# Hybrid layer: modulated norm, attention, depthwise convolution, gated convolutional feed-forward

A Trainium2 kernel in raw Bass, and a series of changes to it. Each change is traced through the code, then its result is given.

The sync engine streams weight tiles into six `raw` slots. Modulation tiles feed the tensor engine directly, while each other tile is split by the scalar engine into `w_hi` and by the vector engine, with gpsimd taking some columns, into `w_lo`, each in three slots. `product` issues three matmuls per call from the high and low parts into one of eight PSUM banks. The vector engine runs the 124 convolution taps, group-norm centring and scaling, bias and gating; the scalar engine runs the activations, and gpsimd fills the relative-bias rows and squares the centred convolution output. The attention heads run in a software pipeline, with group norm, gates and output projection interleaved on the tensor engine. Counting semaphores order the engines: each wait names how many completions of a producer must have landed.

## The inputs

The reference program's inputs, by name, type and shape:

~~~text
x: float32 [1, 256, 1024]
c: float32 [1, 1024]
rel_bias: float32 [8, 32]
ada_w: float32 [1, 1024, 6144]
ada_b: float32 [1, 6144]
norm1_g: float32 [1, 1024]
w_in: float32 [1, 1024, 2560]
q_norm_g: float32 [1, 64]
k_norm_g: float32 [1, 64]
conv_dw_w: float32 [1, 31, 512]
conv_dw_b: float32 [1, 512]
conv_norm_g: float32 [1, 512]
conv_norm_b: float32 [1, 512]
w_out: float32 [1, 1024, 1024]
norm2_g: float32 [1, 1024]
w_up: float32 [1, 1024, 5632]
ffn_dw_w: float32 [1, 3, 5632]
ffn_dw_b: float32 [1, 5632]
w_down: float32 [1, 2816, 1024]
~~~

## The kernel

This version passes the check below. Parts that the changes do not touch are left out, as marked.

~~~python
import math
from contextlib import ExitStack
import numpy as np
import concourse.bass as bass
from concourse import mybir
D_MODEL, SEQ = 1024, 256
HEADS, HEAD_DIM = 8, 64
CONV_TAPS, FFN_TAPS = 31, 3
FFN_HIDDEN = 2816
N_BUCKETS, MAX_DISTANCE = 32, 1024
EPS, NEG = 1e-6, -1e30
P = 128
KT = D_MODEL // P
ST = SEQ // P
CT = D_MODEL // 2 // P
FT = FFN_HIDDEN // P
SLOT = 2048
ADA_GROUPS = [(0, 1, 2, 3), (4, 5, 10, 11), (6, 7, 8, 9)]
UP_DOWN = [("up", 0), ("up", 1)]
for _i in range(FT // 2):
    if _i + 1 < FT // 2:
        UP_DOWN += [("up", 2 * _i + 2), ("up", 2 * _i + 3)]
    UP_DOWN += [("down", _i)]
ADA_AFTER = {("conv", 2): 1, ("conv", 3): 1, ("qk", 0): 1, ("qk", 1): 1, ("qk", 2): 1, ("qk", 3): 2}
ADA_AT_HEAD = (2, 2, 1)
SHARED_K = 3
FIRST = 2
STREAM = [("ada", 0), ("conv", 0), ("ada", 1), ("ada", 2), ("conv", 1),
# ... lines 29 to 31 left out
    if _s not in STREAM:
        STREAM.append(_s)
    for _ in range(ADA_AFTER.get(_s, 0)):
        STREAM.append(("ada", _ada))
        _ada += 1
ADA_LATE = range(_ada, 3 * KT)
STREAM += [("ada", n) for n in ADA_LATE] + [("out", j) for j in range(4)] + UP_DOWN
OUT_TILES = [0, 1, 4, 5, 6, 7, 2, 3]
SPLIT = [x for x in STREAM if x[0] != "ada"]
POOL_LOW = range(3, 10)
AT = {x: n for n, x in enumerate(STREAM)}
SP_AT = {x: m for m, x in enumerate(SPLIT)}
RAW, PARTS = 6, 3
PIECE = SLOT // 4
POOL_FROM = 1280
COLS = {}
_at = 0
for _name, _n in [("c", KT), ("norm1_g", KT), ("norm2_g", KT), ("sh1_b", KT), ("sc1_b", KT), ("sh2_b", KT),
                  ("sc2_b", KT), ("conv_w", CT * CONV_TAPS), ("conv_b", CT), ("gn_g", CT), ("gn_b", CT),
                  ("ffn_w", 2 * FT * FFN_TAPS), ("ffn_b", 2 * FT), ("q_g", 1), ("k_g", 1)]:
    COLS[_name] = (_at, _n)
    _at += _n
N_COLS = _at
TAPS = [(t, i) for p in (0, 2) for i in range(CONV_TAPS) for t in (p, p + 1)]
PAIR_TAPS = (len(TAPS) // 2, len(TAPS))
CONV_BANK = (7, 3)
# ... lines 58 to 65 left out
def hymba_layer(nc, stream, x_t, x_rows, cols_in, ada_b_gates, rel_bias, out):
    f32, f32r = mybir.dt.float32, mybir.dt.float32r
    ALU, ACT = mybir.AluOpType, mybir.ActivationFunctionType
    toeplitz_rows = nc.dram_tensor("toeplitz_rows", [HEADS, 384], f32, kind="Internal").ap()
    ctx = ExitStack()
    with ctx:
        def sb(name, shape, dt=f32):
            return ctx.enter_context(nc.sbuf_tensor(name, shape, dt))
        def sem(name):
            return ctx.enter_context(nc.semaphore(name))
        bank = [ctx.enter_context(nc.psum_tensor(f"bank{i}", [P, 512], f32)) for i in range(8)]
# ... lines 77 to 134 left out
        spare = sb("spare", [P, 2])
        raw_ready = [sem(f"raw_ready{i}") for i in range(RAW)]
        cols_ready, xt_left, xt_right, xr_ready = (sem(s) for s in ("cols_ready", "xt_left", "xt_right", "xr_ready"))
        gates_b_ready, table_ready = sem("gates_b_ready"), sem("table_ready")
        rows_filled, rows_stored, bias_ready = sem("rows_filled"), sem("rows_stored"), sem("bias_ready")
        norm1_copied, norm1_turned, norm1_read, norm1_scale = (
            sem(s) for s in ("norm1_copied", "norm1_turned", "norm1_read", "norm1_scale"))
        pool_step, ones_ready, consts_ready = sem("pool_step"), sem("ones_ready"), sem("consts_ready")
        ada_used, w_used = sem("ada_used"), sem("w_used")
        lo_rest = sem("lo_rest")
        hi_piece, lo_piece = sem("hi_piece"), sem("lo_piece")
        hi_done, lo_done = sem("hi_done"), sem("lo_done")
        silu_c_ready, xsq_left, xsq_right, ssq_ready, rms_ready = (
            sem(s) for s in ("silu_c_ready", "xsq_left", "xsq_right", "ssq_ready", "rms_ready"))
        mod_done, mod_rows_ready, mod_cols_ready = sem("mod_done"), sem("mod_rows_ready"), sem("mod_cols_ready")
        mod_cols_read = sem("mod_cols_read")
        gate_bc, gate_ready, gate2_ready = sem("gate_bc"), sem("gate_ready"), sem("gate2_ready")
        xn_full, xn_hi, xn_lo, xn_lo_pool = (sem(s) for s in ("xn_full", "xn_hi", "xn_lo", "xn_lo_pool"))
        sig_ready, glu_ready = sem("sig_ready"), sem("glu_ready")
# ... lines 154 to 169 left out
        def col(name, i=0):
            a, _ = COLS[name]
            return cols[:, a + i:a + i + 1]
        def cols_of(name):
            a, n = COLS[name]
            return cols[:, a:a + n]
        def slot(kind, i):
            return raw[:, AT[kind, i] % RAW, :]
        def arrived(eng, kind, i):
            n = AT[kind, i]
            eng.wait_ge(raw_ready[n % RAW], 16 * (n // RAW + 1))
        def parts(m):
            return w_hi[:, m % PARTS, :], w_lo[:, m % PARTS, :]
        def conv_sum(j):
            return bank[CONV_BANK[j // 2]][:, (j % 2) * SEQ:(j % 2) * SEQ + SEQ]
        POOL_LOWS = 5
        ROWS = [(0, P, P), (P, 384, 0)]
        GN_BANK = (6, 5)
        OUT_BANK = 4
        HIGH_AT_HEAD = {0: SP_AT["out", 0], 2: SP_AT["out", 1], 4: SP_AT["out", 2], 5: SP_AT["out", 3], 6: SP_AT["up", 0]}
        LOW_AT_HEAD = {1: SP_AT["out", 0], 4: SP_AT["out", 1], 5: SP_AT["out", 2], 6: SP_AT["out", 3], 7: SP_AT["up", 0]}
        block = ctx.enter_context(nc.Block())
        @block.sync
        def _(sp):
            sp.dma_start(xt[:, 0:KT // 2, :], x_t[:, 0:KT // 2, :]).then_inc(xt_left, 16)
            sp.dma_start(xt[:, KT // 2:, :], x_t[:, KT // 2:, :]).then_inc(xt_right, 16)
            sp.dma_start(cols[:, :], cols_in).then_inc(cols_ready, 16)
            for n, (kind, i) in enumerate(STREAM):
                if n >= RAW:
                    k0, i0 = STREAM[n - RAW]
                    if k0 == "ada":
                        sp.wait_ge(ada_used, i0 + 1)
                    else:
                        sp.wait_ge(lo_done, SP_AT[k0, i0] + 1)
                        if SP_AT[k0, i0] in POOL_LOW:
                            sp.wait_ge(lo_rest, POOL_LOW.index(SP_AT[k0, i0]) + 1)
                sp.dma_start(raw[:, n % RAW, :], stream[n]).then_inc(raw_ready[n % RAW], 16)
                if (kind, i) == ("v", 1):
                    sp.wait_ge(rows_stored, 16)
                    sp.dma_start(bias[:, :, :], bass.AP(toeplitz_rows.tensor, 0, [[1, P], [384, HEADS], [1, SEQ]])
                                 ).then_inc(bias_ready, 16)
                if (kind, i) == ("qk", 3):
                    sp.dma_start(gates_b[:, :], ada_b_gates).then_inc(gates_b_ready, 16)
                if (kind, i) == ("up", 0):
                    sp.dma_start(xr[:, :, :], x_rows).then_inc(xr_ready, 16)
            for i in range(2 * ST - 1):
                sp.wait_ge(out_ready, i + 1)
                sp.dma_start(out[i // 2, :, (i % 2) * 512:(i % 2) * 512 + 512], out_rows[:, i, :]).then_inc(stored, 16)
            sp.wait_ge(out_left, 1)
            sp.dma_start(out[ST - 1, :, 512:768], out_rows[:, 2 * ST - 1, 0:256]).then_inc(stored, 16)
            sp.wait_ge(stored, 16 * (2 * ST + 1))
        @block.gpsimd
        def _(pool):
            step = [0]
            def chained(ins):
                step[0] += 1
                ins.then_inc(pool_step, 1)
                pool.wait_ge(pool_step, step[0])
            chained(nc.gpsimd.memset(eps[:, :], EPS))
            nc.gpsimd.memset(ones[:, :], 1.0).then_inc(ones_ready, 1)
            pool.dma_start(table[:, :], rel_bias).then_inc(table_ready, 16)
            chained(nc.gpsimd.memset(half_mean[:, :], 0.0))
            chained(nc.gpsimd.memset(glu[:, :, 0:CONV_TAPS - 1], 0.0))
# ... lines 233 to 248 left out
            buckets = bucket_ranges()
            pool.wait_ge(table_ready, 16)
            nc.gpsimd.memset(bias_rows[:, 0:P - 1], NEG).then_inc(rows_filled, 1)
            nc.gpsimd.memset(bias_rows[:, 383:384], NEG).then_inc(rows_filled, 1)
            def fill_rows(some):
                for b, lo, hi in some:
                    n = hi - lo + 1
                    nc.gpsimd.tensor_copy(bias_rows[:, P - 1 + lo:P + hi],
                                          table[:, b:b + 1].to_broadcast([HEADS, n])).then_inc(rows_filled, 1)
            for k in range(POOL_LOWS):
                if 1 <= k <= 3:
                    fill_rows(buckets[9 * (k - 1):9 * k])
                pool.wait_ge(xn_full, k + 1)
                pool.wait_ge(xn_hi, k + 1)
                nc.gpsimd.tensor_tensor(act_lo[:, k, :], xmod[:, k, :], act_hi[:, k, :].bitcast(f32),
                                        ALU.subtract).then_inc(xn_lo_pool, 1)
            fill_rows(buckets[27:])
            pool.wait_ge(rows_filled, 2 + len(buckets))
            pool.dma_start(toeplitz_rows, bias_rows[:, :]).then_inc(rows_stored, 16)
            for m in POOL_LOW:
                pool.wait_ge(hi_done, m + 1)
                arrived(pool, *SPLIT[m])
                pool.wait_ge(w_used, m - PARTS + 1)
                nc.gpsimd.tensor_tensor(w_lo[:, m % PARTS, POOL_FROM:], slot(*SPLIT[m])[:, POOL_FROM:],
                                        w_hi[:, m % PARTS, POOL_FROM:].bitcast(f32), ALU.subtract).then_inc(lo_rest, 1)
            for g in range(2):
                pool.wait_ge(gn_centred, g + 1)
                nc.gpsimd.tensor_tensor(xmod[:, 2 * g:2 * g + 2, :], conv[:, 2 * g:2 * g + 2, :],
                                        conv[:, 2 * g:2 * g + 2, :], ALU.mult).then_inc(gn_sq, 1)
            pool.wait_ge(xr_ready, 16)
            for t in range(ST):
                pool.wait_ge(x2_part, 2 * t + 1)
                nc.gpsimd.tensor_tensor(xr[:, t, 0:512], xr[:, t, 0:512], tmp[:, 2 * t, :], ALU.add).then_inc(x2_left, 1)
            for k in range(1, KT, 2):
                pool.wait_ge(xn2_hi, k + 1)
                nc.gpsimd.tensor_tensor(act_lo[:, k, :], xt[:, k, :], act_hi[:, k, :].bitcast(f32),
                                        ALU.subtract).then_inc(xn2_lo_pool, 1)
            pool.wait_ge(out_part, 2 * ST)
            nc.gpsimd.tensor_tensor(out_rows[:, 2 * ST - 1, 0:256], xr[:, ST - 1, 512:768], tmp[:, 1, 0:256],
                                    ALU.add).then_inc(out_left, 1)
        @block.scalar
        def _(act):
            def split_hi(m):
                if m >= len(SPLIT):
                    return
                arrived(act, *SPLIT[m])
                if m >= PARTS:
                    act.wait_ge(w_used, m - PARTS + 1)
                nc.scalar.activation(w_hi[:, m % PARTS, :], slot(*SPLIT[m]), ACT.Copy).then_inc(hi_done, 1)
            act.wait_ge(ones_ready, 1)
            nc.scalar.activation(spare[:, 0:1], eps[:, :], ACT.Silu)
# ... lines 300 to 304 left out
            def copy_rows(k):
                act.wait_ge(ada_used, k + 1)
                if k >= 2:
                    act.wait_ge(norm1_turned, k - 1)
                nc.scalar.activation(mod_rows[:, (k % 2) * 2 * P:(k % 2 + 1) * 2 * P], bank[2 + k % 2][:, 0:2 * P],
                                     ACT.Copy).then_inc(norm1_copied, 1)
            act.wait_ge(ssq_ready, 1)
            nc.scalar.activation(rms[:, :], bank[7][:, 0:SEQ], ACT.Sqrt, scale=1.0 / D_MODEL,
                                 bias=eps[:, :]).then_inc(rms_ready, 1)
            def xn_high(k):
                act.wait_ge(xhat_ready, k + 1)
                act.wait_ge(norm1_scale, k + 1)
                nc.scalar.activation(act_hi[:, k, :], xt[:, k, :], ACT.Identity, scale=scale[:, 0, k:k + 1],
                                     bias=shift[:, 0, k:k + 1]).then_inc(xn_hi, 1)
            def split_hi_first(m):
                arrived(act, *SPLIT[m])
                nc.scalar.activation(w_hi[:, m, 0:PIECE], slot(*SPLIT[m])[:, 0:PIECE], ACT.Copy).then_inc(hi_piece, 1)
                nc.scalar.activation(w_hi[:, m, PIECE:], slot(*SPLIT[m])[:, PIECE:], ACT.Copy).then_inc(hi_done, 1)
            copy_rows(0)
            split_hi_first(0)
# ... lines 325 to 332 left out
            def conv_gate(j):
                act.wait_ge(w_used, SP_AT["conv", j] + 1)
                if j >= 2:
                    act.wait_ge(glu_ready, j - 1)
                nc.scalar.activation(glu_gate[:, j % 2, :], bank[j % 2][:, 0:SEQ], ACT.Sigmoid).then_inc(sig_ready, 1)
            def qk_raw_out(j):
                act.wait_ge(w_used, SP_AT["qk", j] + 1)
                nc.scalar.activation(qk[:, j, :], bank[j % 2][:, :], ACT.Copy).then_inc(qk_raw, 1)
                if j >= 2:
                    act.wait_ge(qk_ssq, j - 1)
                nc.scalar.activation(qk_sq[:, j % 2, :], bank[j % 2][:, :], ACT.Square).then_inc(qk_sq_ready, 1)
            def after(m):
                kind, i = SPLIT[m]
                if kind == "conv":
                    conv_gate(i)
                elif kind == "qk":
                    qk_raw_out(i)
                    if i == CT - 1:
                        act.wait_ge(qk_ssq, CT)
                        nc.scalar.activation(qk_stat[:, :], bank[6][:, 0:ST * 16], ACT.Sqrt, scale=1.0 / HEAD_DIM,
                                             bias=eps[:, :]).then_inc(qk_std, 1)
            for m in range(SP_AT["v", 1] + 1):
                if m >= 1:
                    after(m - 1)
                if 1 <= m <= SP_AT["v", 1] - 2:
                    split_hi(m + 2)
            def exps(h):
                for t, (a, b, _) in enumerate(ROWS):
                    n = 2 * h + t
                    act.wait_ge(peaked, h + 1)
                    nc.scalar.activation(prob[:, h % 3, a:b], prob[:, h % 3, a:b], ACT.Exp, bias=npeak[:, n:n + 1],
                                         accum_out=total[:, n:n + 1]).then_inc(exped, 1)
            def turn_copy(h):
                act.wait_ge(turned, h + 1)
                if h >= 2:
                    act.wait_ge(attended, h - 1)
                nc.scalar.activation(prob_t[:, h % 2, :], bank[2][:, 0:384], ACT.Copy).then_inc(turned_copied, 1)
            def att_hi_part(j):
                act.wait_ge(attended, 2 * j + 2)
                nc.scalar.activation(act_hi[:, j, :], bank[3][:, 0:SEQ], ACT.Copy).then_inc(att_hi, 1)
            def gn_deviation():
                act.wait_ge(gn_ssq, 1)
                nc.scalar.activation(gn_stat[:, :], bank[6][:, 0:ST * 8], ACT.Sqrt, scale=1.0 / 64,
                                     bias=eps[:, :]).then_inc(gn_std, 1)
            def gn_swish():
                for j in range(CT):
                    act.wait_ge(gn_scaled, j + 1)
                    nc.scalar.activation(xmod[:, CT + j, :], conv[:, j, :], ACT.Silu, bias=col("gn_b", j)).then_inc(gn_silu, 1)
            nc.scalar.activation(half2[:, 0:1], eps[:, :], ACT.Exp)
            act.wait_ge(w_used, SP_AT["v", 1] + 1)
            for t in range(ST):
                nc.scalar.activation(v[:, t, :], bank[4 + t][:, :], ACT.Copy).then_inc(v_ready, 1)
            exps(0)
            for h in range(HEADS):
                if h % 2 == 0 and h >= 2:
                    att_hi_part(h // 2 - 1)
                if h + 1 < HEADS:
                    exps(h + 1)
                turn_copy(h)
                if h == 1:
                    gn_deviation()
                if h == 4:
                    gn_swish()
                if h in HIGH_AT_HEAD:
                    split_hi(HIGH_AT_HEAD[h])
            att_hi_part(CT - 1)
            nc.scalar.activation(half2[:, 0:1], eps[:, :], ACT.Sqrt)
            split_hi(SP_AT["up", 1])
            for i in range(2 * ST):
                t = i // 2
                if i == 2 * ST - 1:
                    act.wait_ge(x2_half, t + 1)
# ... lines 405 to 407 left out
                    break
                act.wait_ge(x2_right if i % 2 else x2_left, i // 2 + 1)
                nc.scalar.activation(xmod[:, 2 * i:2 * i + 2, :].rearrange("p a b -> p (a b)"),
                                     xr[:, i // 2, (i % 2) * 512:(i % 2) * 512 + 512], ACT.Square,
# ... lines 412 to 421 left out
            for n in range(2):
                act.wait_ge(gate_bc, n + 3)
                nc.scalar.activation(gate[:, 1, n * 512:n * 512 + 512], bank[4 + n][:, :], ACT.Copy).then_inc(gate2_ready, 1)
            for k in range(KT):
                act.wait_ge(x2_turned, k - k % 2 + 2)
                nc.scalar.activation(xt[:, k, :], bank[k // 2][:, (k % 2) * SEQ:(k % 2) * SEQ + SEQ], ACT.Identity,
                                     scale=scale[:, 1, k:k + 1], bias=shift[:, 1, k:k + 1]).then_inc(xn2_full, 1)
            split_hi(SP_AT["up", 2])
            def tap_two(t):
# ... lines 431 to 437 left out
            def gate_silu(t):
                act.wait_ge(tap0, 2 * t + 2)
                nc.scalar.activation(silu_g[:, t % 2, :], ug[:, t % 2, 1, :], ACT.Silu).then_inc(gated, 1)
            def hid_high(t):
                act.wait_ge(hidden, t + 1)
                if t >= 4:
                    act.wait_ge(w_used, SP_AT["down", t // 2 - 2] + 1)
                nc.scalar.activation(hid_hi[:, t % 4, :], hid[:, t % 2, :], ACT.Copy).then_inc(hid_hi_ready, 1)
            m0 = SP_AT["up", 0]
            for m in range(m0, len(SPLIT)):
# ... lines 448 to 457 left out
        @block.vector
        def _(dve):
            def split_lo(m):
                if m >= len(SPLIT):
                    return
                dve.wait_ge(hi_done, m + 1)
                arrived(dve, *SPLIT[m])
                if m >= PARTS:
                    dve.wait_ge(w_used, m - PARTS + 1)
                cut = slice(0, POOL_FROM if m in POOL_LOW else SLOT)
                nc.vector.tensor_tensor(w_lo[:, m % PARTS, cut], slot(*SPLIT[m])[:, cut],
                                        w_hi[:, m % PARTS, cut].bitcast(f32), ALU.subtract).then_inc(lo_done, 1)
            dve.wait_ge(xt_right, 16)
            nc.vector.tensor_tensor(xmod[:, KT // 2:, :], xt[:, KT // 2:, :], xt[:, KT // 2:, :], ALU.mult).then_inc(xsq_right, 1)
            dve.wait_ge(rms_ready, 1)
            nc.vector.reciprocal(rinv[:, :], rms[:, :]).then_inc(rinv_ready, 1)
            dve.wait_ge(rinv_ready, 1)
            dve.wait_ge(xt_left, 16)
            dve.wait_ge(cols_ready, 16)
            nc.vector.tensor_scalar(q_gain[:, :], col("q_g"), HEAD_DIM ** -0.5, None, ALU.mult)
            def split_lo_first(m):
                arrived(dve, *SPLIT[m])
                dve.wait_ge(hi_piece, m + 1)
                nc.vector.tensor_tensor(w_lo[:, m, 0:PIECE], slot(*SPLIT[m])[:, 0:PIECE], w_hi[:, m, 0:PIECE].bitcast(f32),
                                        ALU.subtract).then_inc(lo_piece, 1)
                dve.wait_ge(hi_done, m + 1)
                nc.vector.tensor_tensor(w_lo[:, m, PIECE:], slot(*SPLIT[m])[:, PIECE:], w_hi[:, m, PIECE:].bitcast(f32),
                                        ALU.subtract).then_inc(lo_done, 1)
            def xn_low(k):
                dve.wait_ge(xn_full, k + 1)
                dve.wait_ge(xn_hi, k + 1)
                nc.vector.tensor_tensor(act_lo[:, k, :], xmod[:, k, :], act_hi[:, k, :].bitcast(f32),
                                        ALU.subtract).then_inc(xn_lo, 1)
            def norm1_columns(k):
                dve.wait_ge(norm1_turned, k + 1)
                columns = bank[6 + k % 2]
                nc.vector.tensor_tensor(shift[:, 0, k:k + 1], columns[:, 2 * k:2 * k + 1], col("sh1_b", k), ALU.add)
                nc.vector.tensor_tensor(scale[:, 0, k:k + 1], columns[:, 2 * k + 1:2 * k + 2], col("sc1_b", k),
                                        ALU.add).then_inc(norm1_read, 1)
                dve.wait_ge(norm1_read, k + 1)
                nc.vector.scalar_tensor_tensor(scale[:, 0, k:k + 1], scale[:, 0, k:k + 1], 1.0, col("norm1_g", k), ALU.add,
                                               ALU.mult).then_inc(norm1_scale, 1)
                dve.wait_ge(norm1_scale, k + 1)
            def mod_rows_out():
                dve.wait_ge(mod_done, 2)
                nc.vector.tensor_copy(mod_rows[:, :], bank[7][:, :]).then_inc(mod_rows_ready, 1)
            def norm2_columns():
                dve.wait_ge(mod_cols_ready, 1)
                turned_rows = bank[4][:, :].rearrange("p (j q r) -> p q j r", j=4, q=4)
                nc.vector.tensor_tensor(shift[:, 1, :].rearrange("p (q j) -> p q j", q=2), turned_rows[:, 0:2, :, 0],
                                        cols_of("sh2_b").rearrange("p (q j) -> p q j", q=2), ALU.add)
                nc.vector.tensor_tensor(scale[:, 1, :].rearrange("p (q j) -> p q j", q=2), turned_rows[:, 2:4, :, 0],
                                        cols_of("sc2_b").rearrange("p (q j) -> p q j", q=2), ALU.add).then_inc(mod_cols_read, 1)
                dve.wait_ge(mod_cols_read, 1)
                nc.vector.scalar_tensor_tensor(scale[:, 1, :], scale[:, 1, :], 1.0, cols_of("norm2_g"), ALU.add,
                                               ALU.mult).then_inc(mod_cols_read, 1)
                dve.wait_ge(mod_cols_read, 2)
# ... lines 515 to 528 left out
            done_taps, glus = [0], [0]
            def taps(n):
                for n_tap in range(done_taps[0], min(done_taps[0] + n, len(TAPS))):
                    j, i = TAPS[n_tap]
                    if glus[0] <= j:
                        return
                    w = col("conv_w", j * CONV_TAPS + i)
                    if i == 0:
                        dve.wait_ge(glu_ready, j + 1)
                        nc.vector.tensor_scalar(conv_sum(j), glu[:, j, 0:SEQ], w, col("conv_b", j), ALU.mult,
                                                ALU.add).then_inc(tap, 1)
                    else:
                        dve.wait_ge(tap, TAPS.index((j, i - 1)) + 1)
                        to = conv_sum(j) if i < CONV_TAPS - 1 else conv[:, j, :]
                        nc.vector.scalar_tensor_tensor(to, glu[:, j, i:i + SEQ], w, conv_sum(j),
                                                       ALU.mult, ALU.add).then_inc(tap, 1)
                    done_taps[0] = n_tap + 1
            def after(m):
                kind, j = SPLIT[m]
                if kind == "conv":
                    dve.wait_ge(sig_ready, j + 1)
                    nc.vector.tensor_tensor(glu[:, j, CONV_TAPS - 1:], bank[4 + j if j < FIRST else j % 2][:, SEQ:2 * SEQ],
                                            glu_gate[:, j % 2, :], ALU.mult).then_inc(glu_ready, 1)
                    glus[0] += 1
            dve.wait_ge(consts_ready, 1)
            for m in range(SP_AT["v", 0] + 1):
                if m >= 1:
                    after(m - 1)
                if 1 <= m <= SP_AT["v", 1] - 2:
                    split_lo(m + 2)
                if 2 <= m:
                    taps(14)
            def gn_centre(g):
                dve.wait_ge(gn_mean, g + 1)
                dve.wait_ge(tap, PAIR_TAPS[g])
                both = conv[:, 2 * g:2 * g + 2, :].rearrange("p a b -> p (a b)")
                nc.vector.tensor_tensor(both, both, bank[GN_BANK[g]][:, :], ALU.subtract).then_inc(gn_centred, 1)
            def gn_scale():
                dve.wait_ge(gn_sq, 2)
                for j in range(CT):
                    dve.wait_ge(gn_bc, j // 2 + 1)
                    half = slice((j % 2) * SEQ, (j % 2) * SEQ + SEQ)
                    nc.vector.scalar_tensor_tensor(conv[:, j, :], conv[:, j, :], col("gn_g", j),
                                                   bank[GN_BANK[j // 2]][:, half], ALU.mult, ALU.mult).then_inc(gn_scaled, 1)
            def mix_parts():
# ... lines 574 to 576 left out
                for j in range(CT):
                    dve.wait_ge(mix_hi, j + 1)
                    nc.vector.tensor_tensor(act_lo[:, CT + j, :], xmod[:, CT + j, :], act_hi[:, CT + j, :].bitcast(f32),
                                            ALU.subtract).then_inc(mix_lo, 1)
            def qk_normalise(j):
                dve.wait_ge(qk_bc, j + 1)
                dve.wait_ge(qk_raw, j + 1)
                for part, gain in enumerate((q_gain[:, :], col("k_g"))):
                    cut = slice(part * SEQ, (part + 1) * SEQ)
                    nc.vector.scalar_tensor_tensor(qk[:, j, cut], qk[:, j, cut], gain, bank[j % 2][:, cut], ALU.mult,
                                                   ALU.mult).then_inc(qk_normed, 1)
            dve.wait_ge(qk_std, 1)
            nc.vector.reciprocal(qk_inv[:, :], qk_stat[:, :]).then_inc(qk_inverted, 1)
            taps(4)
            dve.wait_ge(qk_turned, 1)
            nc.vector.tensor_copy(qk_rstd[:, :], bank[6][0:16, SEQ:2 * SEQ]).then_inc(qk_rs, 1)
            taps(len(TAPS))
            qk_normalise(0)
            qk_normalise(1)
            dve.wait_ge(mod_done, 1)
            dve.wait_ge(gates_b_ready, 16)
            nc.vector.tensor_tensor(gates_b[:, :], bank[2][:, :], gates_b[:, :], ALU.add).then_inc(mod_rows_ready, 1)
            qk_normalise(2)
            qk_normalise(3)
            def add_bias(h):
                dve.wait_ge(scores, h + 1)
                if h >= 3:
                    dve.wait_ge(turned, h - 2)
                for t, (a, b, c) in enumerate(ROWS):
                    n = 2 * h + t
                    nc.vector.tensor_tensor_reduce(prob[:, h % 3, a:b], bank[h % 2][:, a:b], bias[:, h, SEQ - 1 - c::-1],
                                                   1.0, 2 * NEG, ALU.add, ALU.max, peak[:, n:n + 1]).then_inc(biased, 1)
                dve.wait_ge(biased, 2 * h + 2)
                nc.vector.tensor_scalar(npeak[:, 2 * h:2 * h + 2], peak[:, 2 * h:2 * h + 2], -1.0, None,
                                        ALU.mult).then_inc(peaked, 1)
# ... lines 612 to 620 left out
            def att_lo_part(j):
                dve.wait_ge(att_hi, j + 1)
                nc.vector.tensor_tensor(act_lo[:, j, :], bank[3][:, 0:SEQ], act_hi[:, j, :].bitcast(f32),
                                        ALU.subtract).then_inc(att_lo, 1)
            dve.wait_ge(bias_ready, 16)
            add_bias(0)
# ... lines 627 to 655 left out
            def x2_diagonal(t):
                dve.wait_ge(x2_std, t + 1)
                nc.vector.reciprocal(rinv2[:, t:t + 1], rms2[:, t:t + 1]).then_inc(x2_rs, 1)
                dve.wait_ge(x2_rs, t + 1)
                nc.vector.tensor_scalar(diag[:, t, :], ident[:, :], rinv2[:, t:t + 1], None, ALU.mult).then_inc(x2_diag, 1)
            def gated_mixer(i):
                half = slice((i % 2) * 512, (i % 2) * 512 + 512)
                dve.wait_ge(mixed, i + 1)
                nc.vector.tensor_tensor(tmp[:, i, :], bank[OUT_BANK + i][:, :], gate[:, 0, half], ALU.mult).then_inc(x2_part, 1)
# ... lines 665 to 694 left out
            def gate_hidden(t):
                dve.wait_ge(gated, t + 1)
                if t >= 2:
                    dve.wait_ge(hid_lo_ready, t - 1)
                nc.vector.tensor_tensor(hid[:, t % 2, :], ug[:, t % 2, 0, :], silu_g[:, t % 2, :],
                                        ALU.mult).then_inc(hidden, 1)
            def hid_low(t):
                dve.wait_ge(hid_hi_ready, t + 1)
                if t >= 4:
                    dve.wait_ge(w_used, SP_AT["down", t // 2 - 2] + 1)
                nc.vector.tensor_tensor(hid_lo[:, t % 4, :], hid[:, t % 2, :], hid_hi[:, t % 4, :].bitcast(f32),
                                        ALU.subtract).then_inc(hid_lo_ready, 1)
# ... lines 707 to 716 left out
            for i in range(2 * ST - 1):
                half = slice((i % 2) * 512, (i % 2) * 512 + 512)
                dve.wait_ge(down_done, i + 1)
                if i == 2:
                    dve.wait_ge(out_ready, 1)
                nc.vector.tensor_tensor(tmp[:, i % 2, :], bank[i][:, :], gate[:, 1, half], ALU.mult).then_inc(out_part, 1)
                dve.wait_ge(out_part, i + 1)
                nc.vector.tensor_tensor(out_rows[:, i, :], xr[:, i // 2, half], tmp[:, i % 2, :], ALU.add).then_inc(out_ready, 1)
# ... lines 725 to 733 left out
        def _(pe):
            def product(o, stat, mov, first, last):
                (sh, sl), (mh, ml) = stat, mov
                nc.tensor.matmul(o, sh, mh, start=first, stop=False)
                nc.tensor.matmul(o, sh, ml, start=False, stop=False)
                return nc.tensor.matmul(o, sl, mh, start=False, stop=last)
            def weights(m, a, n):
                hi, lo = parts(m)
                return hi[:, a:a + n], lo[:, a:a + n]
            def acts(k, a, n):
                return act_hi[:, k, a:a + n], act_lo[:, k, a:a + n]
            def ready(m):
                pe.wait_ge(lo_done, m + 1)
                pe.wait_ge(hi_done, m + 1)
                if m in POOL_LOW:
                    pe.wait_ge(lo_rest, POOL_LOW.index(m) + 1)
            def ada(n, to):
                arrived(pe, "ada", n)
                k = n % KT
                if n == 2 * KT:
                    pe.wait_ge(tap, PAIR_TAPS[0])
                for q in range(4):
                    last = nc.tensor.matmul(bank[to][32 * q:32 * q + 32, :], silu_c[:, k:k + 1].to_broadcast([P, 32]),
                                            slot("ada", n)[:, 512 * q:512 * q + 512], start=(k == 0), stop=(k == KT - 1))
                last.then_inc(ada_used, 1)
            def ada_end(groups):
                pe.wait_ge(ada_used, groups * KT)
                nc.tensor.transpose(bank[7 if groups == 2 else 5][:, SEQ:SEQ + P], ident[:, :], ident[:, :]).then_inc(mod_done, 1)
            def turn_mod_rows(to):
                for j in range(4):
                    last = nc.tensor.transpose(bank[to][:, j * P:(j + 1) * P], mod_rows[:, j * P:(j + 1) * P], ident[:, :])
                last.then_inc(mod_cols_ready, 1)
            def keep_clock(n, to):
                for _ in range(n):
                    nc.tensor.transpose(bank[to][:, 0:P], ident[:, :], ident[:, :])
# ... lines 769 to 771 left out
            for k in range(KT):
                pe.wait_ge(xsq_left if k < KT // 2 else xsq_right, 1)
                last = nc.tensor.matmul(bank[7][:, 0:SEQ], ones[:, :], xmod[:, k, :], start=(k == 0), stop=(k == KT - 1))
            last.then_inc(ssq_ready, 1)
# ... lines 776 to 839 left out
            def pair(m, to):
                for c in range(2):
                    for k in range(KT):
                        last = product(bank[to][:, c * SEQ:(c + 1) * SEQ], weights(m, k * 2 * P + c * P, P),
                                       acts(k, 0, SEQ), k == 0, k == KT - 1)
                last.then_inc(w_used, 1)
            ada_at = [KT]
            def later_ada(after):
                for _ in range(ADA_AFTER.get(after, 0)):
                    ada(ada_at[0], 2)
                    ada_at[0] += 1
# ... lines 851 to 865 left out
            def qk_turn():
                pe.wait_ge(qk_inverted, 1)
                for t in range(ST):
                    last = nc.tensor.transpose(bank[6][0:16, SEQ + t * P:SEQ + (t + 1) * P],
                                               qk_inv[:, t * 16:(t + 1) * 16], ident[:, :])
                last.then_inc(qk_turned, 1)
# ... lines 872 to 892 left out
            def gn_means(g):
                pe.wait_ge(tap, PAIR_TAPS[g])
                for c in range(2):
                    last = nc.tensor.matmul(bank[GN_BANK[g]][:, c * SEQ:(c + 1) * SEQ], half_mean[:, :],
                                            conv[:, 2 * g + c, :], start=True, stop=True)
                last.then_inc(gn_mean, 1)
            def gn_squares():
                for c in range(CT):
                    pe.wait_ge(gn_sq, c // 2 + 1)
                    for t in range(ST):
                        a = t * 8 + 2 * c
                        last = nc.tensor.matmul(bank[6][:, a:a + 2], xmod[:, c, t * P:(t + 1) * P],
                                                to_group[:, 0, 0:2], start=True, stop=True)
                last.then_inc(gn_ssq, 1)
            def gn_turn():
                pe.wait_ge(gn_inverted, 1)
                for t in range(ST):
                    last = nc.tensor.transpose(bank[6][0:8, SEQ + t * P:SEQ + (t + 1) * P], gn_inv[:, t * 8:(t + 1) * 8],
                                               ident[:, :])
                last.then_inc(gn_turned, 1)
            def gn_spread():
                pe.wait_ge(gn_rs, 1)
                for c in range(CT):
                    last = nc.tensor.matmul(bank[GN_BANK[c // 2]][:, (c % 2) * SEQ:(c % 2) * SEQ + SEQ],
                                            from_group[0:8, c, :], gn_rstd[:, :], start=True, stop=True)
                    if c % 2 == 1:
                        last.then_inc(gn_bc, 1)
# ... lines 920 to 927 left out
            def late_ada(n):
                for _ in range(n):
                    ada(ada_at[0], 2 if ada_at[0] < 2 * KT else 7)
                    ada_at[0] += 1
                    if ada_at[0] == 2 * KT:
                        ada_end(2)
# ... lines 934 to 947 left out
            def head_scores(h):
                j, r = h // 2, slice(64 * (h % 2), 64 * (h % 2) + 64)
                pe.wait_ge(qk_normed, max(2 * (j + 1), 2 * CT if h < 2 else 0))
                if h >= 2:
                    pe.wait_ge(biased, 2 * (h - 1))
                for t, (a, b, _) in enumerate(ROWS):
                    last = nc.tensor.matmul(bank[h % 2][:, a:b], qk[r, j, t * P:(t + 1) * P], qk[r, j, SEQ:SEQ + b - a],
                                            start=True, stop=True)
                last.then_inc(scores, 1)
            def head_turn(h):
                pe.wait_ge(normed, h + 1)
                if h >= 1:
                    pe.wait_ge(turned_copied, h)
                for t in range(3):
                    last = nc.tensor.transpose(bank[2][:, t * P:(t + 1) * P], prob[:, h % 3, t * P:(t + 1) * P],
                                               ident[:, :])
                last.then_inc(turned, 1)
# ... lines 965 to 973 left out
            def spread_gate(n):
                nc.tensor.matmul(bank[4 if n < 2 else 2 + n][:, :], ones[32 * n:32 * n + 1, :],
                                 gates_b[32 * n:32 * n + 1, :], start=True, stop=True,
                                 tile_position=(32 * n, 0)).then_inc(gate_bc, 1)
            def out_part(i, banks=range(2 * ST)):
                m, k = SP_AT["out", i // 2], OUT_TILES[i]
# ... lines 980 to 984 left out
                for b in banks:
                    t, n = b // 2, b % 2
                    last = product(bank[OUT_BANK + b][:, :], acts(k, t * P, P),
                                   weights(m, (i % 2) * D_MODEL + n * 512, 512), i == 0, i == KT - 1)
                return last
            head_scores(0)
            head_scores(1)
            gn_means(0)
            pe.wait_ge(v_ready, ST)
            gn_means(1)
            for h in range(HEADS):
                if 1 < h + 1 < HEADS:
                    head_scores(h + 1)
                head_turn(h)
                if h == 0:
                    spread_gate(0)
                elif h == 1:
                    gn_squares()
                elif h == 2:
                    pe.wait_ge(gate_ready, 1)
                    spread_gate(1)
                elif h == 3:
                    pe.wait_ge(mod_rows_ready, 2)
                    pe.wait_ge(gate_ready, 2)
                    turn_mod_rows(4)
                    keep_clock(7, 5)
                    gn_spread()
                elif h == 4:
                    pe.wait_ge(mod_cols_read, 2)
                    out_part(0, [0, 3])
                    pe.wait_ge(gn_scaled, CT)
                    out_part(0, [1, 2])
                elif h == 5:
                    out_part(1).then_inc(w_used, 1)
                    out_part(2)
                elif h == 6:
                    out_part(3).then_inc(w_used, 1)
                    out_part(4)
                else:
                    out_part(5).then_inc(w_used, 1)
                if h < len(ADA_AT_HEAD):
                    late_ada(ADA_AT_HEAD[h])
# ... lines 1027 to 1031 left out
            for t in range(ST):
                out_part(6, [2 * t, 2 * t + 1])
                for b in (2 * t, 2 * t + 1):
                    out_part(7, [b]).then_inc(mixed, 1)
            nc.tensor.transpose(bank[3][:, 0:P], ident[:, :], ident[:, :]).then_inc(w_used, 1)
            for n in range(2):
                pe.wait_ge(x2_part, n + 1)
# ... lines 1039 to 1055 left out
                def step(t, k):
                    for g in range(2):
                        last = product(bank[4 + 2 * t + g][:, 0:SEQ], weights(SP_AT["up", t], k * 2 * P + g * P, P),
                                       acts(k, 0, SEQ), k == 0, k == KT - 1)
                    return last
# ... lines 1061 to 1100 left out
def _layout(x, c, rel_bias, ada_w, ada_b, norm1_g, w_in, q_norm_g, k_norm_g, conv_dw_w, conv_dw_b, conv_norm_g,
            conv_norm_b, w_out, norm2_g, w_up, ffn_dw_w, ffn_dw_b, w_down):
    a = {k: np.asarray(v) for k, v in locals().items()}
    def by_tile(v):
        return v.reshape(-1, P).T
    def pairs(w, first, second, n):
        w = w.reshape(KT, P, -1, P)
        return [np.stack([w[:, :, first + j], w[:, :, second + j]], 2).transpose(1, 0, 2, 3).reshape(P, SLOT)
                for j in range(n)]
# ... lines 1110 to 1135 left out
    parts = {
# ... lines 1137 to 1142 left out
        "q_g": np.tile(a["q_norm_g"][0], 2)[:, None], "k_g": np.tile(a["k_norm_g"][0], 2)[:, None],
# ... lines 1144 to 1154 left out
def kernel(**inputs):
# ... lines 1156 to 1159 left out
    for name, a in _layout(**inputs).items():
        a = np.ascontiguousarray(a)
        arrays[f"in_{name}"] = a
        args.append(nc.dram_tensor(f"in_{name}", a.shape, mybir.dt.from_np(a.dtype), kind="ExternalInput").ap())
    out = nc.dram_tensor("out_0", (ST, P, D_MODEL), mybir.dt.float32, kind="ExternalOutput").ap()
# ... lines 1165 to 1168 left out
~~~

## The check

Each version is built for the chip and then run in the instruction-level simulator with its race detector on. The run must end, and the outputs must be finite and agree with the reference within bounds. A version can fail by a data race (a PSUM bank conflict among them), a semaphore race, a deadlock, NaN or inf, wrong values, a read of memory that it has not written, or a refusal by the build. The simulator fills memory that was never written with NaN and refuses most reads of bytes that still belong to an earlier tile.

## Change 1, to the kernel above

~~~diff
--- before.py
+++ after.py
@@ -201,8 +201,6 @@
                         sp.wait_ge(ada_used, i0 + 1)
                     else:
                         sp.wait_ge(lo_done, SP_AT[k0, i0] + 1)
-                        if SP_AT[k0, i0] in POOL_LOW:
-                            sp.wait_ge(lo_rest, POOL_LOW.index(SP_AT[k0, i0]) + 1)
                 sp.dma_start(raw[:, n % RAW, :], stream[n]).then_inc(raw_ready[n % RAW], 16)
                 if (kind, i) == ("v", 1):
                     sp.wait_ge(rows_stored, 16)
@@ -265,12 +263,6 @@
             fill_rows(buckets[27:])
             pool.wait_ge(rows_filled, 2 + len(buckets))
             pool.dma_start(toeplitz_rows, bias_rows[:, :]).then_inc(rows_stored, 16)
-            for m in POOL_LOW:
-                pool.wait_ge(hi_done, m + 1)
-                arrived(pool, *SPLIT[m])
-                pool.wait_ge(w_used, m - PARTS + 1)
-                nc.gpsimd.tensor_tensor(w_lo[:, m % PARTS, POOL_FROM:], slot(*SPLIT[m])[:, POOL_FROM:],
-                                        w_hi[:, m % PARTS, POOL_FROM:].bitcast(f32), ALU.subtract).then_inc(lo_rest, 1)
             for g in range(2):
                 pool.wait_ge(gn_centred, g + 1)
                 nc.gpsimd.tensor_tensor(xmod[:, 2 * g:2 * g + 2, :], conv[:, 2 * g:2 * g + 2, :],
@@ -464,9 +456,8 @@
                 arrived(dve, *SPLIT[m])
                 if m >= PARTS:
                     dve.wait_ge(w_used, m - PARTS + 1)
-                cut = slice(0, POOL_FROM if m in POOL_LOW else SLOT)
-                nc.vector.tensor_tensor(w_lo[:, m % PARTS, cut], slot(*SPLIT[m])[:, cut],
-                                        w_hi[:, m % PARTS, cut].bitcast(f32), ALU.subtract).then_inc(lo_done, 1)
+                nc.vector.tensor_tensor(w_lo[:, m % PARTS, :], slot(*SPLIT[m]),
+                                        w_hi[:, m % PARTS, :].bitcast(f32), ALU.subtract).then_inc(lo_done, 1)
             dve.wait_ge(xt_right, 16)
             nc.vector.tensor_tensor(xmod[:, KT // 2:, :], xt[:, KT // 2:, :], xt[:, KT // 2:, :], ALU.mult).then_inc(xsq_right, 1)
             dve.wait_ge(rms_ready, 1)
@@ -745,8 +736,6 @@
             def ready(m):
                 pe.wait_ge(lo_done, m + 1)
                 pe.wait_ge(hi_done, m + 1)
-                if m in POOL_LOW:
-                    pe.wait_ge(lo_rest, POOL_LOW.index(m) + 1)
             def ada(n, to):
                 arrived(pe, "ada", n)
                 k = n % KT
~~~

The change removes the gpsimd loop that computed columns from `POOL_FROM` on of `w_lo`, drops the `lo_rest` waits, and has `split_lo` subtract the full width on the vector engine. Two things are to be checked: whether `lo_done` alone covers every `w_lo` write and `raw` read that `ready` and the refill DMA rely on, and whether `gn_centred` alone orders gpsimd's `xmod` squares after earlier `xmod` readers.

`split_lo(m)` waits `hi_done` at `m + 1`, which the scalar engine raises after reading the slot, then `arrived` and, from m of 3, `w_used` at `m - PARTS + 1`. One subtract now reads all 2048 columns of `slot(*SPLIT[m])`, writes all 2048 of `w_lo[:, m % PARTS, :]` and raises `lo_done` by 1. That count stands for both reads of the raw slot and the whole of `w_lo`. The refill waits `lo_done` at `SP_AT[k0, i0] + 1` and `ready(m)` waits `lo_done` and `hi_done` at `m + 1`, so both are covered.

The squares write `xmod` tiles 0 to 3. gpsimd's own reads of them, the `act_lo` subtracts for `range(POOL_LOWS)`, raise `xn_lo_pool`, which the tensor engine waits for in its first products, ahead of `gn_means`, so `gn_mean`, and then `gn_centred`, follow those subtracts.

The tensor engine read them in the `ssq_ready` matmuls, ahead of `gn_means`. The skill's "TensorE: Matmul & The Clock Gate" has matmuls complete in program order, so `gn_mean`, and then `gn_centred`, follow those reads. The vector engine raises `gn_centred` itself, after the `xn_low` reads in its own program.

Verdict: it passes the check.

Result: the version passed the check.

## Change 2, on top of change 1

This one passes the check and is taken as given; later changes start from it.

~~~diff
--- before.py
+++ after.py
@@ -38,12 +38,10 @@
 STREAM += [("ada", n) for n in ADA_LATE] + [("out", j) for j in range(4)] + UP_DOWN
 OUT_TILES = [0, 1, 4, 5, 6, 7, 2, 3]
 SPLIT = [x for x in STREAM if x[0] != "ada"]
-POOL_LOW = range(3, 10)
 AT = {x: n for n, x in enumerate(STREAM)}
 SP_AT = {x: m for m, x in enumerate(SPLIT)}
 RAW, PARTS = 6, 3
 PIECE = SLOT // 4
-POOL_FROM = 1280
 COLS = {}
 _at = 0
 for _name, _n in [("c", KT), ("norm1_g", KT), ("norm2_g", KT), ("sh1_b", KT), ("sc1_b", KT), ("sh2_b", KT),
@@ -141,7 +139,6 @@
             sem(s) for s in ("norm1_copied", "norm1_turned", "norm1_read", "norm1_scale"))
         pool_step, ones_ready, consts_ready = sem("pool_step"), sem("ones_ready"), sem("consts_ready")
         ada_used, w_used = sem("ada_used"), sem("w_used")
-        lo_rest = sem("lo_rest")
         hi_piece, lo_piece = sem("hi_piece"), sem("lo_piece")
         hi_done, lo_done = sem("hi_done"), sem("lo_done")
         silu_c_ready, xsq_left, xsq_right, ssq_ready, rms_ready = (
~~~

## Change 3, on top of change 2

~~~diff
--- before.py
+++ after.py
@@ -487,7 +487,7 @@
                                                ALU.mult).then_inc(norm1_scale, 1)
                 dve.wait_ge(norm1_scale, k + 1)
             def mod_rows_out():
-                dve.wait_ge(mod_done, 2)
+                dve.wait_ge(ada_used, 3 * KT)
                 nc.vector.tensor_copy(mod_rows[:, :], bank[7][:, :]).then_inc(mod_rows_ready, 1)
             def norm2_columns():
                 dve.wait_ge(mod_cols_ready, 1)
@@ -544,8 +544,10 @@
                     after(m - 1)
                 if 1 <= m <= SP_AT["v", 1] - 2:
                     split_lo(m + 2)
-                if 2 <= m:
+                if 2 <= m < SP_AT["v", 0]:
                     taps(14)
+                elif m == SP_AT["v", 0]:
+                    taps(13)
             def gn_centre(g):
                 dve.wait_ge(gn_mean, g + 1)
                 dve.wait_ge(tap, PAIR_TAPS[g])
@@ -578,14 +580,16 @@
             taps(4)
             dve.wait_ge(qk_turned, 1)
             nc.vector.tensor_copy(qk_rstd[:, :], bank[6][0:16, SEQ:2 * SEQ]).then_inc(qk_rs, 1)
-            taps(len(TAPS))
+            taps(7)
             qk_normalise(0)
             qk_normalise(1)
-            dve.wait_ge(mod_done, 1)
+            dve.wait_ge(ada_used, 2 * KT)
             dve.wait_ge(gates_b_ready, 16)
             nc.vector.tensor_tensor(gates_b[:, :], bank[2][:, :], gates_b[:, :], ALU.add).then_inc(mod_rows_ready, 1)
+            taps(9)
             qk_normalise(2)
             qk_normalise(3)
+            taps(4)
             def add_bias(h):
                 dve.wait_ge(scores, h + 1)
                 if h >= 3:
~~~

The change replaces two vector-engine waits on `mod_done` with waits on `ada_used` and divides the remaining convolution taps among smaller `taps` calls. Two things are to be checked: whether the `taps` calls together issue all of `TAPS`, so that `tap` reaches `PAIR_TAPS[1]`, and whether `ada_used` at `2 * KT` and `3 * KT` means that `bank[2]` and `bank[7]` are complete and free of tensor-engine writes.

`TAPS` has 2 × 31 × 2 = 124 entries, so `PAIR_TAPS[1]` is 124. Before `out`, `SPLIT` holds four `conv`, four `qk` and two `v` entries, with `v` 1 after `v` 0, so `SP_AT["v", 0]` is at most 8. The loop then issues at most 6 × 14 + 13 = 97 taps, and the calls of 4, 7, 9 and 4 bring the sum to at most 121. At least three are missing, among them both `i` = 30 taps, which would write `conv[:, 2, :]` and `conv[:, 3, :]`.

`ada_used` rises on the last matmul of each tile, and matmuls complete in program order, so 16 and 24 mean finished banks. Before rewriting `bank[2]`, the tensor engine passes `head_scores(0)`, whose `qk_normed` wait of 8 needs normalisations behind the vector engine's read. `bank[7]` is next written after `mod_rows_ready` 2. Those waits hold.

`gn_means(1)` waits `tap` at 124 against at most 121 and parks the tensor engine ahead of every `head_turn`. `gn_mean` stays at 1, the vector engine parks in `gn_centre(1)` on 2, and gpsimd parks on `gn_centred` 2. The kernel cannot end.

Verdict: it deadlocks.

Result: the version deadlocked.

~~~text
DeadlockException: Deadlock detected!
simulate(): machine quiescent with 44 timeline(s) still parked — deadlock:
  core 0 I-123: parked on SemWait { wait: SyncWait { sync_type: semaphore, id: 122, ant_name: Some("ada_used"), wait_mode: sem_ge_imm, wait_value: Some(20), wait_reg: None }, receive_overhead_ns: 0 }
  core 0 I-1267: parked on SemWait { wait: SyncWait { sync_type: semaphore, id: 171, ant_name: Some("gn_mean"), wait_mode: sem_ge_imm, wait_value: Some(2), wait_reg: None }, receive_overhead_ns: 11 }
  core 0 I-2655: parked on DeviceAcquire { device: Engine { engine: PE, component: WAIT_STAGE }, role: OTHER, parts: DeviceParts { mask: 65535, mode: 0 } }
[cut]
~~~

## Change 4, on top of change 2

~~~diff
--- before.py
+++ after.py
@@ -261,7 +261,7 @@
             pool.wait_ge(rows_filled, 2 + len(buckets))
             pool.dma_start(toeplitz_rows, bias_rows[:, :]).then_inc(rows_stored, 16)
             for g in range(2):
-                pool.wait_ge(gn_centred, g + 1)
+                pool.wait_ge(gn_centred, 1 if g == 0 else 3)
                 nc.gpsimd.tensor_tensor(xmod[:, 2 * g:2 * g + 2, :], conv[:, 2 * g:2 * g + 2, :],
                                         conv[:, 2 * g:2 * g + 2, :], ALU.mult).then_inc(gn_sq, 1)
             pool.wait_ge(xr_ready, 16)
@@ -337,6 +337,9 @@
                 elif kind == "qk":
                     qk_raw_out(i)
                     if i == CT - 1:
+                        for n, b in enumerate((3, 5)):
+                            act.wait_ge(gate_bc, n + 1)
+                            nc.scalar.activation(gate[:, 0, n * 512:n * 512 + 512], bank[b][:, :], ACT.Copy).then_inc(gate_ready, 1)
                         act.wait_ge(qk_ssq, CT)
                         nc.scalar.activation(qk_stat[:, :], bank[6][:, 0:ST * 16], ACT.Sqrt, scale=1.0 / HEAD_DIM,
                                              bias=eps[:, :]).then_inc(qk_std, 1)
@@ -361,8 +364,14 @@
                 nc.scalar.activation(act_hi[:, j, :], bank[3][:, 0:SEQ], ACT.Copy).then_inc(att_hi, 1)
             def gn_deviation():
                 act.wait_ge(gn_ssq, 1)
-                nc.scalar.activation(gn_stat[:, :], bank[6][:, 0:ST * 8], ACT.Sqrt, scale=1.0 / 64,
+                nc.scalar.activation(gn_stat[:, :], bank[0][:, 0:ST * 8], ACT.Sqrt, scale=1.0 / 64,
                                      bias=eps[:, :]).then_inc(gn_std, 1)
+            def mod_rows_out():
+                act.wait_ge(ada_used, 3 * KT)
+                nc.scalar.activation(mod_rows[:, :], bank[7][:, :], ACT.Copy).then_inc(mod_rows_ready, 1)
+            def gn_rstd_out():
+                act.wait_ge(gn_turned, 1)
+                nc.scalar.activation(gn_rstd[:, :], bank[0][0:8, SEQ:2 * SEQ], ACT.Copy).then_inc(gn_rs, 1)
             def gn_swish():
                 for j in range(CT):
                     act.wait_ge(gn_scaled, j + 1)
@@ -379,9 +388,11 @@
                     exps(h + 1)
                 turn_copy(h)
                 if h == 1:
+                    mod_rows_out()
+                elif h == 6:
                     gn_deviation()
-                if h == 4:
-                    gn_swish()
+                elif h == 7:
+                    gn_rstd_out()
                 if h in HIGH_AT_HEAD:
                     split_hi(HIGH_AT_HEAD[h])
             att_hi_part(CT - 1)
~~~

The change adds scalar-engine copies of the gates, `mod_rows` and `gn_rstd`, moves `gn_deviation` to bank 0 and head 6, drops the `gn_swish` call, and raises gpsimd's second `gn_centred` wait to 3. Two things are to be checked: whether `gate_bc` can reach 2 before the scalar engine increments `v_ready`, and whether `gn_centred` is incremented three times before the second `gn_sq` is needed.

After the last `qk` tile, the scalar engine now meets `act.wait_ge(gate_bc, n + 1)`, first at 1. Behind it in program order stand the `Sqrt` that raises `qk_std` and, after the loop, the two copies that raise `v_ready`. `gate_bc` rises in `spread_gate`, whose first call is in head 0, behind `head_scores(0)` and `pe.wait_ge(v_ready, ST)`.

The circle closes before that. The vector engine waits `qk_std` at 1 before the reciprocal that raises `qk_inverted`, and before every `qk_normalise`. `qk_turn` waits `qk_inverted`, and `head_scores(0)` waits `qk_normed` at 8 with the count at 0. So `spread_gate(0)` is never issued, `gate_bc` stays at 0 and the scalar engine never moves.

At the second place, `gn_centre` adds 1 per group and `GN_BANK` has two entries, so `gn_centred` ends at 2 against gpsimd's wait of 3. `gn_sq` would stop at 1 while `gn_scale` waits for 2. That second fault lies later, because `gn_centre` needs `gn_means`, which follows `head_scores(0)` on the tensor engine.

Verdict: it deadlocks.

Result: the version deadlocked.

~~~text
DeadlockException: Deadlock detected!
simulate(): machine quiescent with 54 timeline(s) still parked — deadlock:
  core 0 I-115: parked on SemWait { wait: SyncWait { sync_type: semaphore, id: 122, ant_name: Some("ada_used"), wait_mode: sem_ge_imm, wait_value: Some(16), wait_reg: None }, receive_overhead_ns: 0 }
  core 0 I-1179: parked on SemWait { wait: SyncWait { sync_type: semaphore, id: 150, ant_name: Some("qk_std"), wait_mode: sem_ge_imm, wait_value: Some(1), wait_reg: None }, receive_overhead_ns: 7 }
  core 0 I-1181: parked on DeviceAcquire { device: Engine { engine: DVE, component: WAIT_STAGE }, role: OTHER, parts: DeviceParts { mask: 65535, mode: 0 } }
  core 0 I-1183: parked on DeviceAcquire { device: Engine { engine: DVE, component: WAIT_STAGE }, role: OTHER, parts: DeviceParts { mask: 65535, mode: 0 } }
[cut]
~~~
